# A change to a kernel

A Trainium2 kernel in Tile. Each change is traced through the code before it is run; then its result is given, and at the end why.

## The reference

~~~python
import jax, jax.numpy as jnp
from jax import lax
import numpy as np
D_MODEL = 1024
BATCH = 1
SEQ = 512
DEPTH = 1
CHUNK = 64
CONV_CH = D_MODEL
CONV_WIDTH = 31
SG_WIDTH = D_MODEL
SG_HEADS = 8
SG_HEAD_DIM = SG_WIDTH // SG_HEADS
SG_BLOCK = 128
N_GROUPS = 4
EXPERTS_PER_GROUP = 8
N_EXPERTS = N_GROUPS * EXPERTS_PER_GROUP
TOP_K = 2
D_EXPERT = D_MODEL // 2
EXPERT_BLOCK = 256
IN_COLS = 2 * CONV_CH + 2 * SG_WIDTH + 2 * D_MODEL
EPS = 1e-6
kernel_name = "hybrid_conformer_gmlp_hmoe_block"
def rms_norm(x, g):
    xf = x.astype(jnp.float32)
    y = xf * lax.rsqrt(jnp.mean(xf * xf, axis=-1, keepdims=True) + EPS)
    return (y * g.astype(jnp.float32)).astype(x.dtype)
def layer_norm(x, g, b):
    xf = x.astype(jnp.float32)
    mu = jnp.mean(xf, axis=-1, keepdims=True)
    var = jnp.mean(jnp.square(xf - mu), axis=-1, keepdims=True)
    y = (xf - mu) * lax.rsqrt(var + EPS)
    return (y * g.astype(jnp.float32) + b.astype(jnp.float32)).astype(x.dtype)
def conformer_conv_branch(a, conv_w, conv_b, ln_g, ln_b, w_o, b_o):
    a1, a2 = jnp.split(a, 2, axis=-1)
    a = a1 * jax.nn.sigmoid(a2)
    kern = conv_w[:, None, :]
    y = lax.conv_general_dilated(
        a, kern, window_strides=(1,), padding=[(CONV_WIDTH - 1, 0)],
        dimension_numbers=("NWC", "WIO", "NWC"), feature_group_count=CONV_CH) + conv_b
    y = jax.nn.silu(layer_norm(y, ln_g, ln_b))
    return y @ w_o + b_o
def spatial_gating_branch(z, ln_g, ln_b, w_s, b_s, w_o, b_o):
    z = jax.nn.gelu(z, approximate=False)
    u, v = jnp.split(z, 2, axis=-1)
    v = layer_norm(v, ln_g, ln_b)
    bsz, seq, _ = v.shape
    n_blk = seq // SG_BLOCK
    v = v.reshape(bsz, n_blk, SG_BLOCK, SG_HEADS, SG_HEAD_DIM)
    blk = np.arange(SG_BLOCK) // CHUNK
    mask = jnp.asarray(blk[:, None] >= blk[None, :])
    w = w_s * mask[None].astype(w_s.dtype)
    sv = jnp.einsum("hqk,bnkhc->bnqhc", w, v) + b_s.T[:, :, None]
    s = u * sv.reshape(bsz, seq, SG_WIDTH)
    return s @ w_o + b_o
def hierarchical_moe(h, w_rg, b_rg, w_re, b_re, w_gate, w_up, w_down):
    bsz, seq, d = h.shape
    n_tok = bsz * seq
    xt = h.reshape(n_tok, d)
    g_logits = (xt @ w_rg + b_rg).astype(jnp.float32)
    g_prob = jax.nn.softmax(g_logits, axis=-1)
    g_sel = jnp.argmax(g_logits, axis=-1)
    g_w = jnp.take_along_axis(g_prob, g_sel[:, None], axis=-1)
    e_logits = (xt @ w_re + b_re).astype(jnp.float32).reshape(n_tok, N_GROUPS, EXPERTS_PER_GROUP)
    e_logits = jnp.take_along_axis(e_logits, g_sel[:, None, None], axis=1)[:, 0]
    top_v, top_i = lax.top_k(e_logits, TOP_K)
    e_w = jax.nn.softmax(top_v, axis=-1) * g_w
    expert_id = g_sel[:, None] * EXPERTS_PER_GROUP + top_i
    n_assign = n_tok * TOP_K
    flat_e = expert_id.reshape(-1)
    order = jnp.argsort(flat_e)
    sorted_e = flat_e[order]
    sorted_tok = order // TOP_K
    sorted_w = e_w.reshape(-1)[order]
    counts = jnp.bincount(flat_e, length=N_EXPERTS)
    starts = jnp.cumsum(counts) - counts
    padded = ((counts + EXPERT_BLOCK - 1) // EXPERT_BLOCK) * EXPERT_BLOCK
    pad_ends = jnp.cumsum(padded)
    pad_starts = pad_ends - padded
    dest = pad_starts[sorted_e] + jnp.arange(n_assign) - starts[sorted_e]
    n_blocks = -(-n_assign // EXPERT_BLOCK) + N_EXPERTS
    cap = n_blocks * EXPERT_BLOCK
    x_pad = jnp.zeros((cap, d), h.dtype).at[dest].set(xt[sorted_tok])
    block_e = jnp.minimum(
        jnp.searchsorted(pad_ends, jnp.arange(n_blocks) * EXPERT_BLOCK, side="right"), N_EXPERTS - 1)
    def run_block(args):
        xb, e = args
        return (jax.nn.silu(xb @ w_gate[e]) * (xb @ w_up[e])) @ w_down[e]
    y_pad = lax.map(run_block, (x_pad.reshape(n_blocks, EXPERT_BLOCK, d), block_e)).reshape(cap, d)
    y = y_pad[dest] * sorted_w[:, None].astype(h.dtype)
    out = jnp.zeros((n_tok, d), h.dtype).at[sorted_tok].add(y)
    return out.reshape(bsz, seq, d)
def setup_inputs(seed: int = 0) -> dict:
    key = jax.random.key(seed)
    ks = jax.random.split(key, 28)
    L, D = DEPTH, D_MODEL
    nrm = lambda k, shape, s: jax.random.normal(k, shape, jnp.float32) * s
    return {
        "x": nrm(ks[0], (BATCH, SEQ, D), 1.0),
        "norm_mix_g": 1.0 + nrm(ks[1], (L, D), 0.02),
        "w_in": nrm(ks[2], (L, D, IN_COLS), D ** -0.5),
        "b_in": nrm(ks[3], (L, IN_COLS), 0.02),
        "conv_w": nrm(ks[4], (L, CONV_WIDTH, CONV_CH), CONV_WIDTH ** -0.5),
        "conv_b": nrm(ks[5], (L, CONV_CH), 0.02),
        "conv_ln_g": 1.0 + nrm(ks[6], (L, CONV_CH), 0.02),
        "conv_ln_b": nrm(ks[7], (L, CONV_CH), 0.02),
        "w_conv_out": nrm(ks[8], (L, CONV_CH, D), CONV_CH ** -0.5),
        "b_conv_out": nrm(ks[9], (L, D), 0.02),
        "sg_ln_g": 1.0 + nrm(ks[10], (L, SG_WIDTH), 0.02),
        "sg_ln_b": nrm(ks[11], (L, SG_WIDTH), 0.02),
        "w_sg": nrm(ks[12], (L, SG_HEADS, SG_BLOCK, SG_BLOCK), SG_BLOCK ** -0.5),
        "b_sg": 1.0 + nrm(ks[13], (L, SG_HEADS, SG_BLOCK), 0.02),
        "w_sg_out": nrm(ks[14], (L, SG_WIDTH, D), SG_WIDTH ** -0.5),
        "b_sg_out": nrm(ks[15], (L, D), 0.02),
        "w_out": nrm(ks[16], (L, D, D), D ** -0.5),
        "b_out": nrm(ks[17], (L, D), 0.02),
        "norm_ffn_g": 1.0 + nrm(ks[18], (L, D), 0.02),
        "w_router_group": nrm(ks[19], (L, D, N_GROUPS), D ** -0.5),
        "b_router_group": nrm(ks[20], (L, N_GROUPS), 0.01),
        "w_router_expert": nrm(ks[21], (L, D, N_EXPERTS), D ** -0.5),
        "b_router_expert": nrm(ks[22], (L, N_EXPERTS), 0.01),
        "w_expert_gate": nrm(ks[23], (L, N_EXPERTS, D, D_EXPERT), D ** -0.5),
        "w_expert_up": nrm(ks[24], (L, N_EXPERTS, D, D_EXPERT), D ** -0.5),
        "w_expert_down": nrm(ks[25], (L, N_EXPERTS, D_EXPERT, D), D_EXPERT ** -0.5),
        "norm_final_g": 1.0 + nrm(ks[26], (D,), 0.02),
    }
def reference(x, norm_mix_g, w_in, b_in, conv_w, conv_b, conv_ln_g, conv_ln_b, w_conv_out, b_conv_out,
              sg_ln_g, sg_ln_b, w_sg, b_sg, w_sg_out, b_sg_out, w_out, b_out, norm_ffn_g,
              w_router_group, b_router_group, w_router_expert, b_router_expert,
              w_expert_gate, w_expert_up, w_expert_down, norm_final_g):
    for l in range(DEPTH):
        h = rms_norm(x, norm_mix_g[l])
        proj = h @ w_in[l] + b_in[l]
        a, z, gate_logits = jnp.split(proj, [2 * CONV_CH, 2 * CONV_CH + 2 * SG_WIDTH], axis=-1)
        y_a = conformer_conv_branch(a, conv_w[l], conv_b[l], conv_ln_g[l], conv_ln_b[l],
                                    w_conv_out[l], b_conv_out[l])
        y_b = spatial_gating_branch(z, sg_ln_g[l], sg_ln_b[l], w_sg[l], b_sg[l],
                                    w_sg_out[l], b_sg_out[l])
        g_a, g_b = jnp.split(jax.nn.sigmoid(gate_logits), 2, axis=-1)
        x = x + (g_a * y_a + g_b * y_b) @ w_out[l] + b_out[l]
        h = rms_norm(x, norm_ffn_g[l])
        x = x + hierarchical_moe(h, w_router_group[l], b_router_group[l], w_router_expert[l],
                                 b_router_expert[l], w_expert_gate[l], w_expert_up[l], w_expert_down[l])
    return rms_norm(x, norm_final_g)
_drawn_inputs = setup_inputs
def setup_inputs(seed=0):
    import zlib
    import numpy as np
    out = dict(_drawn_inputs(seed))
    spreads = {}
    factors = {'conv_ln_g': 17.69,
     'conv_ln_b': 19.413,
     'b_conv_out': 13.057,
     'sg_ln_g': 23.862,
     'sg_ln_b': 22.137,
     'b_sg': 21.276,
     'b_router_group': 34.952,
     'b_router_expert': 23.284,
     'norm_final_g': 7.834,
     'conv_b': 2.85,
     'b_sg_out': 8.0,
     'b_out': 7.282,
     'norm_ffn_g': 6.158}
    for name, (base, spread) in spreads.items():
        noise = np.random.default_rng([zlib.crc32(name.encode()), seed]).standard_normal(out[name].shape)
        drawn = base * np.exp(spread * noise) if base else spread * noise
        out[name] = __import__('jax').numpy.asarray(drawn.astype(out[name].dtype))
    for name, factor in factors.items():
        out[name] = (out[name] * factor).astype(out[name].dtype)
    return out
~~~

## The kernel

This version passes the check below. Parts that the changes do not touch are left out, as marked.

~~~python
from contextlib import ExitStack
import numpy as np
import concourse.bass as bass
import concourse.tile as tile
from concourse import mybir
F32 = mybir.dt.float32
FR = mybir.dt.float32r
I32 = mybir.dt.int32
F16 = mybir.dt.float16
AF = mybir.ActivationFunctionType
ALU = mybir.AluOpType
AX = mybir.AxisListType
PSUM = bass.MemoryType.PSUM
DRAM = bass.MemoryType.DRAM
# ... lines 15 to 23 stand in the diff
EPS = 1e-6
PAD = CW - 1
BIG = 1.0e30
(V_BA1, V_BA2, V_BU, V_BGB, V_BGA, V_BCO, V_BSO, V_CB, V_CG, V_CBB, V_SG, V_SB) = range(12)
R_GM, R_BV, R_GF, R_BO, R_GN, R_BS, R_BR = (0, 1024, 2048, 3072, 4096, 5120, 6144)
ROWS = 6144 + 36
def pack(x, norm_mix_g, w_in, b_in, conv_w, conv_b, conv_ln_g, conv_ln_b, w_conv_out, b_conv_out,
         sg_ln_g, sg_ln_b, w_sg, b_sg, w_sg_out, b_sg_out, w_out, b_out, norm_ffn_g,
         w_router_group, b_router_group, w_router_expert, b_router_expert,
         w_expert_gate, w_expert_up, w_expert_down, norm_final_g):
    a = {k: np.asarray(v) for k, v in locals().items()}
    f = np.float32
    win = a["w_in"][0].reshape(KT, 128, 6, 8, 128).transpose(2, 3, 1, 0, 4)
    def proj(w):
        return w[0].reshape(KT, 128, 8, 128).transpose(2, 1, 0, 3)
    def chunk(t0, t1):
        return np.concatenate([t0, t1], axis=2).reshape(128, 2048)
    wco, wso = proj(a["w_conv_out"]), proj(a["w_sg_out"])
    ch = [chunk(win[0, j], win[1, j]) for j in range(8)]
    tok = lambda w: [w.reshape(KT, 128, D)[kh * 4:kh * 4 + 4, :, c * 512:c * 512 + 512].transpose(1, 0, 2).reshape(128, 2048)
                     for c in range(2) for kh in range(2)]
    ch += tok(a["w_in"][0][:, 3 * D:4 * D])
    ch += [chunk(win[2, 2 * j], win[2, 2 * j + 1]) for j in range(4)]
    for s, w in ((5, wso), (4, wco)):
        for j in range(4):
            ch.append(chunk(win[s, 2 * j], win[s, 2 * j + 1]))
            ch.append(chunk(w[2 * j], w[2 * j + 1]))
    ch += tok(a["w_out"][0])
    bi = a["b_in"][0].reshape(6, 8, 128)
    vec = lambda n: a[n][0].reshape(8, 128)
    vs = [bi[0], bi[1], bi[2], bi[5], bi[4], vec("b_conv_out"), vec("b_sg_out"), vec("conv_b"),
          vec("conv_ln_g"), vec("conv_ln_b"), vec("sg_ln_g"), vec("sg_ln_b")]
    cw = a["conv_w"][0].reshape(CW, 8, 128).transpose(2, 1, 0)[:, DJ].reshape(128, len(DJ) * CW)
    cz = np.concatenate([a["conv_w"][0][::-1], np.zeros((1, D), f)]).reshape(8, 4, 8, 4, 32)
    cp = np.stack([cz[:, :, j] for j in PJ]).transpose(2, 4, 0, 3, 1).reshape(128, len(PJ) * 32)
    wr = np.concatenate([a["w_router_group"][0], a["w_router_expert"][0]], axis=1)
    wr = wr.reshape(KT, 128, 36).transpose(1, 0, 2).reshape(128, KT * 36)
    cst = np.concatenate([np.stack(vs).transpose(2, 0, 1).reshape(128, 96), cw, cp, wr], axis=1)
    rows = np.concatenate([a["norm_mix_g"][0], bi[3].reshape(-1), a["norm_ffn_g"][0], a["b_out"][0],
                           a["norm_final_g"], a["b_sg"][0].reshape(-1), a["b_router_group"][0],
# ... lines 64 to 70 left out
def body(tc, nc, d, out, dbg=None):
# ... lines 72 to 85 left out
    h2d = ddr.tile([T, D], F32, name="h2d")
    yd = ddr.tile([2 * T, D], F32, name="yd")
    yo = ddr.tile([2 * T, D], F32, name="yo")
# ... lines 89 to 95 left out
    def rowb(c0, n):
        return bass.AP(tensor=rows.tensor, offset=rows.offset + c0, ap=[[0, 128], [1, n]])
# ... lines 98 to 120 left out
        if he is None:
            act.activation(HI[i], src, AF.Copy)
        else:
            for e, a, b in he:
                if e is act:
                    act.activation(HI[i][:, a:b], src[:, a:b], AF.Copy)
                else:
                    e.tensor_copy(HI[i][:, a:b], src[:, a:b])
        n = 2048 - np_
        h = HI[i].bitcast(F32)
        if n:
            dve.tensor_tensor(LO[i][:, :n], src[:, :n], h[:, :n], ALU.subtract)
        if np_:
            pool.tensor_tensor(LO[i][:, n:], src[:, n:], h[:, n:], ALU.subtract)
    def split(i, np_=1024, he=None):
        if i < NCH:
            split_into(i, F[i], np_, he)
    def w3(i):
        r = lambda t: t.rearrange("p (k c) -> p k c", k=4 if 8 <= i < 12 or i >= 32 else KT)
        return r(HI[i]), r(LO[i])
    xs = big.tile([128, NB, D], F32, name="xs", tag="st")
    gr = tmp.tile([1, D], F32, name="gr", tag="wg", bufs=1)
    sp.dma_start(xs[:, 0], x[:128])
    act.dma_start(gr, rows[:, R_GM:R_GM + D])
    sp.dma_start(xs[:, 1], x[128:256])
    stage(0)
    for b in range(2, NB):
        sp.dma_start(xs[:, b], x[b * 128:(b + 1) * 128])
    sp.dma_start(cs, cst)
    stage(1)
    dve.memset(eps, EPS)
    vali = keep.tile([128, 8], F32, name="vali")
    slot = keep.tile([128, 128], F32, name="slot")
    i8 = keep.tile([128, NOV], F32, name="i8")
    for t_, pat, base, mul in ((vali, [[128, 8]], 1, 1), (slot, [[1, 128]], 0, 0), (i8, [[1, NOV]], 0, 0)):
        pool.iota(t_, pattern=pat, base=base, channel_multiplier=mul, allow_small_or_imprecise_dtypes=True)
    dve.tensor_scalar(ident, slot, 1.0, vali[:, 0:1], ALU.add, ALU.is_equal)
    desc = keep.tile([128, NE], F32, name="desc")
    pool.iota(desc, pattern=[[-1, NE]], base=NE, channel_multiplier=0, allow_small_or_imprecise_dtypes=True)
# ... lines 160 to 174 stand in the diff
    dve.tensor_scalar(qt4, vali[:, 0:1], 32.5, None, ALU.is_ge)
    for q in (64.5, 96.5):
        dve.scalar_tensor_tensor(qt4, vali[:, 0:1], q, qt4, ALU.is_ge, ALU.add)
    gp = [aux(), aux()]
    for hf in range(2):
        pe.matmul(gp[hf], ones[:1], gr[:, hf * 512:hf * 512 + 512], start=True, stop=True)
    sel = keep.tile([128, 32], F32, name="sel")
    dve.tensor_tensor(sel, ident[:, :32], ident[:, 32:64], ALU.add)
    for q in (64, 96):
        dve.tensor_tensor(sel, sel, ident[:, q:q + 32], ALU.add)
    tri16 = keep.tile([128, 128], F16, name="tri16")
    ones16 = keep.tile([128, 128], F16, name="ones16")
    ecol = keep.tile([NE, 128], F16, name="ecol")
    dve.tensor_scalar(ecol, slot[:NE], 0.0, vali[:NE, 0:1], ALU.mult, ALU.add)
    dve.tensor_scalar(tri16, slot, 1.0, vali[:, 0:1], ALU.add, ALU.is_gt)
    pool.memset(ones16, 1.0)
    st = tmp.tile([128, 3 * NB + 1], F32, name="st1", tag="st1", bufs=1)
    act.activation(st[:, 3 * NB:], eps, AF.Sqrt)
    def pair(name, dt=FR):
        return [big.tile([128, KT, T], dt, name=f"{name}{q}", tag="st") for q in range(2)]
    hT = pair("hT")
    cA, cY = pair("cv", F32)
    def evac_hl(hi, lo, p):
        act.activation(hi, p, AF.Copy)
        dve.tensor_tensor(lo, p, hi.bitcast(F32), ALU.subtract)
    def head_a(b):
        sq = tmp.tile([128, D], F32, name="sq", tag="bv", bufs=1)
        act.activation(sq, xs[:, b], AF.Square, accum_out=st[:, b:b + 1])
        rsqrt(st[:, NB + b:NB + b + 1], st[:, b:b + 1], st[:, 2 * NB + b:2 * NB + b + 1], 1.0 / D)
    def head_s(b, hs=(0, 1)):
        for hf in hs:
            xx = xs[:, b, hf * 512:hf * 512 + 512]
            dve.scalar_tensor_tensor(xx, xx, st[:, NB + b:NB + b + 1], gp[hf], ALU.mult, ALU.mult)
    def head_b(b, mid=None):
        for hf in range(2):
            if hf and mid:
                mid()
            p = acc()
            for k in range(4):
# ... lines 214 to 273 left out
    def conv_shift(j):
        xv = CT[j][0]
        for q in range(4):
            for g in range(4):
                sp.dma_start(xv[q * 32:q * 32 + 32, g, 28 + q:540], cA[g * 32:g * 32 + 32, j, :T - q])
# ... lines 279 to 286 left out
    def taps(j):
        def tap(s_):
            def f():
# ... lines 290 to 292 left out
                else:
                    dve.scalar_tensor_tensor(cY[:, j, s_:], cA[:, j, :T - s_], cw(j, t), cY[:, j, s_:],
# ... lines 295 to 303 left out
    def mm_tok(p, hi, lo, mv, b, kh):
        n = 0
        bs = slice(b * 128, (b + 1) * 128)
# ... lines 307 to 313 left out
    def unit_a(i):
# ... lines 315 to 317 left out
        if i == 0:
            def part(b, n, w, m):
                bs = slice(b * 256, (b + 1) * 256)
# ... lines 321 to 342 left out
        sg = tmp.tile([128, T], F32, name="sg", tag="sg")
# ... lines 344 to 391 left out
    def unit_u(i):
# ... lines 393 to 396 left out
        for q in range(2):
# ... lines 398 to 402 left out
            u = tmp.tile([128, T], F32, name="u", tag="sg")
# ... lines 404 to 421 left out
    def unit_g(i, vb):
        hi, lo = w3(i)
        pre(i)
        for q in range(2):
# ... lines 426 to 431 left out
            SG[j] = tmp.tile([128, T], F32, name="sgt", tag="sgt")
            act.activation(SG[j], p, AF.Sigmoid, bias=vec(vb, j))
    def unit_yb(i):
# ... lines 435 to 438 left out
        if i == 17:
            S["mB"] = keep.tile([128, KT, T], F32, name="mB", tag="X")
# ... lines 441 to 446 left out
    def unit_ya(i):
        hi, lo = w3(i)
        pre(i)
        if i == 25:
            S["m"] = [[t[:, q] for q in range(2)] for t in
                      (big.tile([128, 2, KT, T // 2], FR, name=f"mT{g}", tag="st") for g in range(2))]
        for q in range(2):
# ... lines 454 to 456 left out
            m = tmp.tile([128, T], F32, name="m", tag="s1")
# ... lines 458 to 461 left out
    def colsum(src):
# ... lines 463 to 466 left out
        q = tmp.tile([128, T], F32, name="cs", tag="s1")
# ... lines 468 to 483 left out
    def conv_ln_z():
        p = colsum2(S["q"])
        r = tmp.tile([128, 2, T], F32, name="crs", tag="bv", bufs=1)
# ... lines 487 to 524 left out
    for c in range(4):
        cs_ = slice(c * 256, c * 256 + 256)
# ... lines 527 to 539 left out
    def bc(t, n):
        return t.unsqueeze(len(t.shape)).to_broadcast(list(t.shape) + [n])
# ... lines 542 to 547 left out
    lgp, tab = acc(), acc()
    tabT = tab[:NE, 128:256]
# ... lines 550 to 579 left out
    def route_norm(b):
        bs = slice(b, b + 1)
        dve.tensor_reduce(sr[:, 0, bs], ss[:, b], AX.X, ALU.add)
        rsqrt(sr[:, 1, bs], sr[:, 0, bs], sr[:, 2, bs], 1.0 / D)
    def route_sel(b):
        bs = slice(b, b + 1)
# ... lines 586 to 591 left out
        dve.scalar_tensor_tensor(k4, gl, gmx[:, bs], desc[:, :NG], ALU.is_equal, ALU.mult)
# ... lines 593 to 597 left out
        dve.scalar_tensor_tensor(t[2], t[1], v8[:, 0:1], desc, ALU.is_ge, ALU.add)
# ... lines 599 to 601 left out
        dve.tensor_scalar(S16[:, b], t[2], w8[:, 1:2], None, ALU.is_ge)
        for j in range(2):
            dve.tensor_scalar(A[:, j, b], t[2], w8[:, j:j + 1], None, ALU.is_equal)
        if b + 1 < NB:
            dve.tensor_tensor(P16[:, b + 1], P16[:, b], S16[:, b], ALU.add)
        vb = vali.rearrange("p (j b) -> p j b", j=2)[:, :, b]
        dve.tensor_tensor(ov, A[:, :, b], bc(vb, NE), ALU.mult)
    def route_rank(b):
        t, ov, oh = scratch(b)
        p = acc()
        pe.matmul(p[:, :NE], tri16, S16[:, b], start=True, stop=False)
        pe.matmul(p[:, :NE], ones16, P16[:, b], start=False, stop=True)
        for j in range(2):
            r = rk[:, j * NB + b:j * NB + b + 1]
            dve.scalar_tensor_tensor(t[3], A[:, j, b], 1.0, p[:, :NE], ALU.mult, ALU.mult, accum_out=r)
        for j in range(2):
            r = rk[:, j * NB + b:j * NB + b + 1]
            dve.tensor_scalar(oh[:, j], slot, r, None, ALU.is_equal)
    def route_tab(b):
        t, ov, oh = scratch(b)
        for j in range(2):
            pe.matmul(tab[:, :NS], oh[:, j], ov[:, j, :NS], start=b + j == 0, stop=b + j == NB, skip_group_check=True)
            pe.matmul(tabT, ov[:, j], oh[:, j], start=False, stop=b + j == NB, skip_group_check=True)
    def h2_out(b):
        h2[b] = m1.tile([128, D], F32, name=f"h2{b}", tag="ysb", bufs=2)
        act.activation(h2[b], X2[:, b], AF.Copy, scale=sr[:, 1, b:b + 1])
        pool.dma_start(h2d[b * 128:(b + 1) * 128], h2[b])
    steps = [(0, kh, b) for kh in range(2) for b in range(NB)] + [(1, kh, b) for b in range(NB) for kh in range(2)]
    split(34, 1024)
    for n, (c, kh, b) in enumerate(steps):
        out_mm(c, kh, b)
        if n == NB - 1:
            split(35, 1024)
        done = lambda lag, cs_: n >= lag and steps[n - lag][1] and steps[n - lag][0] in cs_
        for lag, f in ((1, out_tr), (2, out_logits)):
            if done(lag, (0, 1)):
                f(steps[n - lag][0], steps[n - lag][2])
        for lag, f in ((1, route_norm), (2, h2_out), (2, route_sel), (4, route_rank), (5, route_tab)):
            if done(lag, (1,)):
# ... lines 641 to 662 stand in the diff
        tag_of[k] = f"w{t}"
        return m2.tile([128, 4096], F32, name=f"w{k}", tag=f"w{t}")
    lay = sorted(range(NSLOT), key=lambda k: SLOTS[k])
    W0 = {k: wtile(k, SLOTS[k]) for k in lay if SLOTS[k] < 7}
    XG = [m2.tile([128, D], F32, name=f"xg{q}", tag=f"xg{q}") for q in range(2)]
    pads = [m2.tile([128, DE], F32, name=f"pad{q}", tag=q) for q in ("sg", "h")]
    for q in ("hh", "hl"):
        m2.tile([128, DE], F32, name=f"room{q}", tag=q)
    W0.update({k: wtile(k, SLOTS[k]) for k in lay if SLOTS[k] >= 7})
    inflight, scattered = [], []
    after = mybir.DependencyInfo(mybir.DependencyClass.Sync, mybir.DependencyReason.DATA)
    def throttle(ins):
        inflight.append(ins)
        if len(inflight) > DEEP:
            tc.add_manual_dep(ins.ins, inflight[-1 - DEEP].ins.name, after, reason="loads in turn")
    def piece():
        k = nld[0]
        if k >= len(loads) or (loads[k][0] == "Y" and not scattered):
            return
        nld[0] += 1
        n, q = loads[k]
        W[n, q] = W0.pop(k) if k in W0 else wtile(k)
        if n == "late":
            late()
            return
        if n == "Y":
            Y = W[n, q].rearrange("p (b c) -> p b c", b=NB)
            sp.dma_start(Y, yd[q * T:q * T + T].rearrange("(b p) c -> p b c", p=128))
            return
        r = order[n]
        if r < NS:
            throttle(sp.dma_start(W[n, q], wexp[r, q]))
            return
        if r not in EV:
            EV[r] = nc.values_load(eid[0:1, r:r + 1], engines=(mybir.EngineType.SP,), min_val=0, max_val=NE - 1,
                                   skip_runtime_bounds_check_because="an expert's number")
        parts = {(NE - 1, 0): 2, (NE - 1, 1): 4, (NE - 1, 2): 4}.get((n, q), 1)
        v = lambda t: t.rearrange("p (h k) -> p h k", h=1 if q == 2 else 2)
        step = 4096 // parts // (1 if q == 2 else 2)
        for z in range(parts):
            zs = slice(z * step, (z + 1) * step)
            src = wexp[bass.ds(EV[r], 1), q].rearrange("o p (h k) -> p (o h) k", h=1 if q == 2 else 2)
            ins = sp.dma_start(v(W[n, q])[:, :, zs], src[:, :, zs])
            if z == 0:
                throttle(ins)
    for _ in range(3 * NS):
        piece()
    out_tr(1, NB - 1)
    route_norm(NB - 1)
    route_tab(NB - 3)
    out_logits(1, NB - 1)
    h2_out(NB - 1)
    route_rank(NB - 2)
    route_tab(NB - 2)
    for q in range(2):
        pool.memset(XG[q], 0.0)
    route_sel(NB - 1)
    route_rank(NB - 1)
    route_tab(NB - 1)
    fill = [0, 0]
    def sm(shape):
        n = int(np.prod(shape))
        q = 0 if fill[0] + n <= DE else 1
        v = pads[q][:, fill[q]:fill[q] + n]
        fill[q] += n
        if len(shape) > 1:
# ... lines 729 to 740 stand in the diff
    gi, si = kt_([NE], "gi", I32), kt_([NE], "si", I32)
    eid = kt_([NE], "eid", I32)
    def gather(n):
        if n >= NE:
            return
        r = order[n]
        m = cap[r]
# ... lines 748 to 754 stand in the diff
    pe.matmul(pc[:, :NE], ones16, P16[:, NB - 1], start=True, stop=False)
    pe.matmul(pc[:, :NE], ones16, S16[:, NB - 1], start=False, stop=True)
    pe.matmul(pc[:NE, 64:65], P16[:, NB - 1], ones16[:, :1], start=False, stop=False, skip_group_check=True)
    pe.matmul(pc[:NE, 64:65], S16[:, NB - 1], ones16[:, :1], start=False, stop=True, skip_group_check=True)
    krow, kcol, kr, cnt = sm([NE]), sm([1]), kt_([1], "kr"), sm([1])
    dve.tensor_tensor(krow, pc[:, :NE], kre, ALU.add)
    dve.tensor_tensor(kcol[:NE], pc[:NE, 64:65], kce[:NE, 0:1], ALU.add)
    kg = sm([NE])
    dve.scalar_tensor_tensor(kg[:NE], krow[:NE], kcol[:NE], ones[:NE, :NE], ALU.is_gt, ALU.mult, accum_out=kr[:NE])
    Pm = sm([NE // 2]).bitcast(F16)[:NE]
    dve.tensor_scalar(Pm, slot[:NE, :NE], kr[:NE], None, ALU.is_equal)
    pq = acc()
    pe.matmul(pq[:, :NE], ecol, Pm, start=True, stop=True)
    dve.tensor_scalar(eid, pq[:, :NE], -1.0, None, ALU.add)
    tT = sm([3, 64]).rearrange("p a b -> p (a b)").bitcast(F16).rearrange("p (q s) -> p q s", q=3)[:NE]
    act.activation(tT[:, 0], tabT, AF.Copy)
    for q in (2, 4):
# ... lines 772 to 785 stand in the diff
        gather(q)
    E, XT = {}, {}
    def x_tr(n):
        if n >= NE:
            return
        m = rows_(order[n])
        xg = XG[n % len(XG)]
        XT[n] = xT = m1.tile([128, KT, m], F32, name="xT", tag=("xh", "xl")[n % 2])
        nb = max(1, m * KT // 512)
        kb = KT // nb
        for hf in range(nb):
            p = aux()
            for k in range(kb):
                kk = hf * kb + k
                pe.transpose(p[:, k * m:(k + 1) * m], xg[:m, kk * 128:(kk + 1) * 128], ident[:m, :m])
            pv = p[:, :kb * m].rearrange("p (k t) -> p k t", k=kb)
            ks = slice(hf * kb, hf * kb + kb)
# ... lines 803 to 809 stand in the diff
            E[n]["g"], E[n]["u"] = (p[64:128, :256 if tiny else DE], p[:64, :256 if tiny else DE]) if small else (p, acc())
        w = W[n, c].rearrange("p (q k f) -> p q k f", q=2, k=4)
        for kk in range(4):
            kt = c * 4 + kk
            if tiny:
                for i in range(4):
                    f = i % 2 * 256
                    pe.matmul(E[n]["p"][i * 32:i * 32 + 32, :256], XT[n][:, kt], w[:, 1 - i // 2, kk, f:f + 256],
                              start=kt == 0, stop=kt == KT - 1, skip_group_check=True)
                continue
            for q in range(2):
                pe.matmul(E[n]["gu"[q]], XT[n][:, kt], w[:, q, kk], start=kt == 0, stop=kt == KT - 1,
                          skip_group_check=True)
    def glu(n):
        m = max(64, rows_(order[n]))
        fw = 256 if order[n] >= NMID else DE
        s_ = m2.tile([128, DE], F32, name="sg", tag="sg")[:m, :fw]
        act.activation(s_, E[n]["g"], AF.Silu)
        E[n]["h"] = h = m2.tile([128, DE], F32, name="h", tag="h")[:m, :fw]
        if n == NE - 1:
            dve.scalar_tensor_tensor(h, s_, LT["ws"][:m], E[n]["u"], ALU.mult, ALU.mult)
        else:
            dve.tensor_tensor(h, s_, E[n]["u"], ALU.mult)
    def h_tr(n):
        m = max(64, rows_(order[n]))
        nk = 2 if order[n] >= NMID else 4
        p = acc()
        for k in range(nk):
            pe.transpose(p[:, k * m:(k + 1) * m], E[n]["h"][:, k * 128:(k + 1) * 128], ident[:m, :m])
        hh = m2.tile([128, nk, m], F32, name="hh", tag="hh")
        act.activation(hh, p[:, :nk * m].rearrange("p (k t) -> p k t", k=nk), AF.Copy)
        E[n]["hT"] = hh
    ydh = yd.rearrange("t (h c) -> (t h) c", h=2)
    def down_mm(n, y, first=True):
        w = W[n, 2].rearrange("p (k f) -> p k f", k=4)
        for kt in range(4):
            for hf in range(2):
                pe.matmul(y[hf], E[n]["hT"][:, kt], w[:, kt, hf * 512:hf * 512 + 512], start=first and kt == 0,
                          stop=kt == 3, skip_group_check=True)
    ydq = yd.rearrange("t (h c) -> (t h) c", h=4)
    def down_tiny(n):
        r = order[n]
        w = W[n, 2].rearrange("p (k f) -> p k f", k=4)
        p = acc()
        for kt in range(4):
            f = kt // 2 * 32
            for i in range(4):
                pe.matmul(p[i * 32:i * 32 + 32, :256], E[n]["hT"][:, kt % 2, f:f + 32], w[:, kt, i * 256:i * 256 + 256],
                          start=kt == 0, stop=kt == 3, skip_group_check=True)
        ysb = m1.tile([128, 256], F32, name="ysb", tag="ysb", bufs=2)
        act.activation(ysb, p[:, :256], AF.Copy)
# ... lines 861 to 867 stand in the diff
        p = acc()
        y = [p[:64], p[64:]] if small else [p, acc()]
        if n >= NE - NLATE:
            late_down(n, y)
            return
        down_mm(n, y)
        ysb = m1.tile([128, 512 if small else D], F32, name="ysb", tag="ysb", bufs=2)
        if small:
            act.activation(ysb, p, AF.Copy)
        else:
            act.activation(ysb[:, :512], y[0], AF.Copy)
            dve.tensor_copy(ysb[:, 512:], y[1])
        r = order[n]
        m = 64 + cap[r] if small else cap[r]
        pool.indirect_dma_start(out=ydh if small else yd,
                                out_offset=bass.IndirectOffsetOnAxis(ap=si[:m, r:r + 1], axis=0),
                                in_=ysb[:m], in_offset=None, bounds_check=(4 if small else 2) * T - 1, oob_is_err=False)
    wt, fs = kt_([4, NB], "wt"), kt_([3, NB], "fs")
    ge, gs = kt_([NB, NG], "ge"), kt_([NB], "gs")
    LT = {"ws": kt_([1], "ws")}
    f1, same = kt_([3], "f1"), m2.tile([128, 128], F32, name="same", tag="hl")
    sv, so = kt_([2, 2], "sv"), kt_([1], "so", I32)
# ... lines 890 to 896 stand in the diff
        dve.tensor_copy(cnt[:NE], pc[:NE, 64:65])
        dve.tensor_scalar(cc, slot[:NE], 0.0, cnt[:NE], ALU.mult, ALU.add)
        pe.matmul(pq[:, NE:2 * NE], cc, Pm, start=True, stop=True)
        dve.tensor_tensor(krow, pq[:, NE:2 * NE], capr, ALU.subtract)
        dve.tensor_reduce(mx, krow, AX.X, ALU.max)
        dve.tensor_scalar(over, mx, 0.0, None, ALU.is_gt)
        dve.tensor_tensor(ge, LG[:, :, :NG], bc(gmx, NG), ALU.subtract)
        act.activation(ge, ge, AF.Exp)
        dve.tensor_reduce(gs, ge, AX.X, ALU.add)
        dve.reciprocal(gs, gs)
        dve.tensor_tensor(wt[:, 0], V8[:, :, 1], V8[:, :, 0], ALU.subtract)
        act.activation(wt[:, 0], wt[:, 0], AF.Exp)
        dve.tensor_scalar(wt[:, 1], wt[:, 0], 1.0, None, ALU.add)
        dve.reciprocal(wt[:, 1], wt[:, 1])
        dve.tensor_tensor(wt[:, 2], wt[:, 1], gs, ALU.mult)
        dve.tensor_tensor(wt[:, 3], wt[:, 2], wt[:, 0], ALU.mult)
        dve.tensor_tensor(same.rearrange("p (q s) -> p q s", q=2), ident[:, :64].unsqueeze(1).to_broadcast([128, 2, 64]),
                          ident[:, 64:].unsqueeze(1).to_broadcast([128, 2, 64]), ALU.add)
    def late():
        t = W["late", 0]
        LT["gnb"] = t[:, :D]
        sp.dma_start(LT["gnb"], rowb(R_GN, D))
        LT["oh"] = t[:, D:D + T]
        LT["wr"] = t[:, 2 * D:3 * D].rearrange("p (j t) -> p j t", j=2)
        LT["io"], LT["tm"] = t[:, 3 * D:3 * D + T], t[:, 3 * D + T:]
        LT["o1"], LT["ot"] = LT["wr"][:, 1], LT["wr"][:, 0, :256].rearrange("p (b s) -> p b s", b=NB)
        pool.iota(LT["io"], pattern=[[1, T]], base=0, channel_multiplier=0, allow_small_or_imprecise_dtypes=True)
    def late_rows(j):
        p = aux()
        for b in range(NB):
            dg = LT["tm"][:, b * 128:b * 128 + 128]
            dve.tensor_scalar(dg, ident, wt[:, 2 + j, b:b + 1], None, ALU.mult)
            pe.matmul(p[:, b * 128:b * 128 + 128], ones, dg, start=True, stop=True)
        act.activation(LT["wr"][:, j], p, AF.Copy)
    def late_oh(q):
        last = q == 1
        oh = LT["tm"] if last else LT["oh"]
        tm = LT["o1"] if last else LT["tm"]
        dve.scalar_tensor_tensor(oh, LT["io"], sv[:, q, 0:1], LT["wr"][:, 0], ALU.is_equal, ALU.mult)
# ... lines 936 to 945 left out
    def late_down(n, y):
        if n == NE - NLATE:
# ... lines 948 to 951 left out
        h = slice(0, 64) if n == NE - NLATE else slice(64, 128)
# ... lines 953 to 971 left out
    for _ in range(NSLOT - 3 * NS):
# ... lines 973 to 975 left out
    for n in range(NE - 1):
# ... lines 977 to 984 left out
        if n == NE - NLATE:
# ... lines 986 to 991 left out
    while nld[0] < len(loads):
# ... lines 993 to 1019 left out
    finish_b(O, (0,))
    glu(NE - 1)
    finish_b(O, (1, 2, 3))
    for b in range(3):
        late_x(b)
    h_tr(NE - 1)
    late_x(3)
    act.activation(f1[:, 0:1], eps, AF.Sqrt)
    down_mm(NE - 1, y, False)
    o31 = m1.tile([128, DE], F32, name="o31", tag="ysb", bufs=2)
    act.activation(o31, p, AF.Square, accum_out=f1[:, 0:1])
    q = aux()
    pe.matmul(q[:, 0:1], same, f1[:, 0:1], start=True, stop=True)
    rsqrt(f1[:, 1:2], q[:, 0:1], f1[:, 2:3], 1.0 / D)
    dve.scalar_tensor_tensor(o31, p, f1[:, 1:2], LT["tm"], ALU.mult, ALU.mult)
    pool.indirect_dma_start(out=out.rearrange("t (h c) -> (t h) c", h=2),
                            out_offset=bass.IndirectOffsetOnAxis(ap=so, axis=0), in_=o31, in_offset=None,
                            bounds_check=2 * T - 1, oob_is_err=False)
    def overflow():
        p = acc()
        down_mm(NE - 1, [p[:64], p[64:]])
        y1 = m1.tile([128, DE], F32, name="y1", tag="ysb", bufs=2)
        dve.tensor_copy(y1, p)
        for b in range(NB):
            late_add([LT["o1"][:64], LT["o1"][64:]], [y1[:64], y1[64:]], b)
        kept = [tag_of[loads.index(q)] for q in (("late", 0), (NE - 1, 2))]
        free = [f"w{t}" for t in SLOTS if f"w{t}" not in kept]
        z = m2.tile([128, DE], F32, name="z", tag=free[0])
        pool.memset(z, 0.0)
        zero_rows(yo, z)
        fill[:] = [0, 0]
        pads[:] = [m2.tile([128, DE], F32, name=f"opad{q}", tag=q) for q in ("sg", "h")]
        pn = acc()
        for b in range(NB):
            pe.matmul(pn[:NE, :128], S16[:, b], ones16, start=b == 0, stop=b == NB - 1)
        n16 = m2.tile([128, 2, 128], F16, name="n16", tag="hl")
        nv = n16[:NE, 0]
        ce, cd, ov = sm([1])[:NE], sm([NE // 2]).bitcast(F16)[:NE], sm([128])[:NE]
        dve.tensor_scalar(ce, kr[:NE], NBIG - 0.5, 64.0, ALU.is_lt, ALU.mult)
# ... lines 1059 to 1064 stand in the diff
        dve.tensor_scalar(nv, ov, 0.0, None, ALU.is_gt)
        for c in (128.0, 256.0, 384.0):
            dve.scalar_tensor_tensor(nv, ov, c, nv, ALU.is_gt, ALU.add)
        pb = acc()
        pe.matmul(pb[:, :NE + 1], nv, tri16[:NE, :NE + 1], start=True, stop=True)
        pe.matmul(pb[:, 64:64 + NE], ones16[:NE], cd, start=True, stop=True)
        base, capb = sm([NE + 1]), sm([NE])
        dve.tensor_copy(base, pb[:, :NE + 1])
        dve.tensor_copy(capb, pb[:, 64:64 + NE])
        rb, rm, ob, t8, ro = sm([8]), sm([8]), sm([8]), sm([8]), sm([8])
        Aq = A.rearrange("p j b e -> p (j b) e")
        pa = m1.tile([128, NOV, NE], F32, name="pa", tag="xh")
        dve.tensor_tensor(pa[:, :8], Aq, capb.unsqueeze(1).to_broadcast([128, 8, NE]), ALU.mult)
        dve.tensor_reduce(ro, pa[:, :8], AX.X, ALU.add)
        dve.tensor_tensor(ro, rk, ro, ALU.subtract)
        dve.tensor_scalar(rb, ro, 0.0, None, ALU.is_ge)
        for c in (128.0, 256.0, 384.0):
            dve.scalar_tensor_tensor(rb, ro, c, rb, ALU.is_ge, ALU.add)
        dve.scalar_tensor_tensor(rm, rb, -128.0, ro, ALU.mult, ALU.add)
        dve.tensor_scalar(rm, rm, 128.0, None, ALU.add)
        dve.tensor_tensor(pa[:, :8], Aq, base[:, :NE].unsqueeze(1).to_broadcast([128, 8, NE]), ALU.mult)
        dve.tensor_reduce(ob, pa[:, :8], AX.X, ALU.add)
        dve.scalar_tensor_tensor(ob, rb, -1.0, ob, ALU.add, ALU.add)
        dve.tensor_scalar(t8, rb, 0.0, -1000.0, ALU.is_equal, ALU.mult)
        dve.tensor_tensor(ob, ob, t8, ALU.add)
        oh2 = m1.tile([128, 8, 128], F16, name="oh2", tag="xl")
        dve.tensor_tensor(oh2, slot.unsqueeze(1).to_broadcast([128, 8, 128]), bc(rm, 128), ALU.is_equal)
        ov2 = n16[:, 1, :8 * NOV].rearrange("p (q i) -> p q i", q=8)
        o2 = sm([8, NOV])
        dve.tensor_tensor(o2, i8.unsqueeze(1).to_broadcast([128, 8, NOV]), bc(ob, NOV), ALU.is_equal)
        dve.tensor_tensor(ov2, o2, bc(vali, NOV), ALU.mult)
        p2 = acc()
        for q in range(8):
            pe.matmul(p2[:, :NOV], oh2[:, q], ov2[:, q], start=q == 0, stop=q == 7)
        gi2, si2 = kt_([NOV], "gi2", I32), kt_([NOV], "si2", I32)
        slots(p2[:, :NOV], NOV, gi2, si2)
        ei = sm([NOV])
        dve.tensor_tensor(pa, base[:, 1:].unsqueeze(1).to_broadcast([128, NOV, NE]), bc(i8, NE), ALU.is_le)
        dve.tensor_reduce(ei, pa, AX.X, ALU.add)
        dve.tensor_scalar(ei, ei, float(NE - 1), None, ALU.min)
        wi, wf, p1 = kt_([3, NOV], "wi", I32), sm([NOV]), sm([1])
        dve.tensor_scalar(p1, vali[:, 0:1], -1.0, None, ALU.add)
# ... lines 1107 to 1115 left out
        for i in range(NOV):
# ... lines 1117 to 1120 left out
            pool.indirect_dma_start(out=xg, out_offset=None, in_=h2d,
                                    in_offset=bass.IndirectOffsetOnAxis(ap=gi2[:, i:i + 1], axis=0),
                                    bounds_check=T - 1, oob_is_err=False)
            xT = m1.tile([128, KT, 128], F32, name="xTo", tag="xh")
            for hf in range(2):
# ... lines 1126 to 1129 left out
                ks = slice(hf * 4, hf * 4 + 4)
# ... lines 1131 to 1151 left out
            pool.indirect_dma_start(out=yo, out_offset=bass.IndirectOffsetOnAxis(ap=si2[:, i:i + 1], axis=0),
                                    in_=ysb, in_offset=None, bounds_check=2 * T - 1, oob_is_err=False)
# ... lines 1154 to 1158 left out
        for j in range(2):
            sp.dma_start(Yo[j].rearrange("p (b c) -> p b c", b=NB), yo[j * T:j * T + T].rearrange("(b p) c -> p b c", p=128))
# ... lines 1161 to 1171 left out
def kernel(**inputs):
# ... lines 1173 to 1178 left out
    out = nc.dram_tensor("out", [T, D], F32, kind="ExternalOutput").ap()
# ... lines 1180 to 1182 left out
    return r.results[0]["out"].reshape(1, T, D)
~~~

## The check

Each version is built for the chip and then run in the instruction-level simulator with its race detector on. The run must end, and the outputs must be finite and agree with the reference within bounds. A version can fail by a data race, a semaphore race, a deadlock, NaN or inf, wrong values, a read of memory that it has not written, or a refusal by the build. The simulator fills memory that was never written with NaN and refuses most reads of bytes that still belong to an earlier tile. Tile gives a tile its slot at its first write; tiles of one tag take their slots in the order in which the code first writes them, while other ready work may be reordered; a deadlock over slots is found when the kernel is built.

## Change 1, to the kernel above

~~~diff
--- before.py
+++ after.py
@@ -15,9 +15,9 @@
 T, D, NB, KT, H, CW = 512, 1024, 4, 8, 8, 31
 NE, NG, EPG, DE = 32, 4, 8, 512
 NCH = 36
-NS, NBIG, DEEP, NLATE, LATE_AT = 2, 8, 2, 3, -16
-NOV, NMID = 14, 18
-ORDER = "tsb" * 6 + "t" * 8 + "s" * 4
+NS, NBIG, DEEP, NLATE, LATE_AT = 3, 8, 2, 3, -16
+NOV, NMID = 15, 18
+ORDER = "tsb" * 5 + "t" * 9 + "s" * 5
 PJ = (2, 4, 6)
 DJ = [j for j in range(8) if j not in PJ]
 CN = 96 + CW * len(DJ) + 32 * len(PJ)
@@ -160,15 +160,16 @@
     dve.tensor_scalar(desc, desc, 1.0 / 64, None, ALU.mult)
     kre, kce, hf01 = (keep.tile([128, n], F32, name=q) for q, n in (("kre", NE), ("kce", 2), ("hf01", 1)))
     dve.tensor_copy(kre, desc)
-    dve.tensor_scalar(kre[:, :NS], desc[:, :NS], 4096.0, None, ALU.add)
+    dve.tensor_scalar(kre[:, :NS], desc[:, :NS], 65536.0, None, ALU.mult)
     dve.tensor_scalar(kce[:, 0:1], vali[:, 0:1], -1.0 / 64, (NE + 1) / 64.0, ALU.mult, ALU.add)
-    dve.tensor_scalar(kce[:, 1:2], vali[:, 0:1], NS + 0.5, 4096.0, ALU.is_le, ALU.mult)
-    dve.tensor_tensor(kce[:, 0:1], kce[:, 0:1], kce[:, 1:2], ALU.add)
+    dve.tensor_scalar(kce[:, 1:2], vali[:, 0:1], NS + 0.5, 65535.0, ALU.is_le, ALU.mult)
+    dve.scalar_tensor_tensor(kce[:, 0:1], kce[:, 0:1], kce[:, 1:2], kce[:, 0:1], ALU.mult, ALU.add)
     dve.tensor_scalar(hf01, vali[:, 0:1], 64.5, None, ALU.is_ge)
     ones = keep.tile([128, 128], F32, name="ones")
     pool.memset(ones, 1.0)
     capr = keep.tile([128, NE], F32, name="capr")
-    pool.memset(capr[:, :NBIG], 128.0)
+    pool.memset(capr[:, :NS], 64.0)
+    pool.memset(capr[:, NS:NBIG], 128.0)
     pool.memset(capr[:, NBIG:NMID], 64.0)
     pool.memset(capr[:, NMID:], 32.0)
     qt4 = keep.tile([128, 1], F32, name="qt4")
@@ -641,22 +642,24 @@
                 f(steps[n - lag][2])
     mq.close()
     m2 = es.enter_context(tc.tile_pool(name="m2", bufs=1, reuse_waits="tile"))
-    cap = [128] * NS + [min(128 if r < NBIG else 64 if r < NMID else 32, 2 * T // (r - NS + 1)) for r in range(NS, NE)]
+    cap = [64] * NS + [min(128 if r < NBIG else 64 if r < NMID else 32, 2 * T // (r - NS + 1)) for r in range(NS, NE)]
     order, left = list(range(NS)), {"b": list(range(NS, NBIG)), "s": list(range(NBIG, NMID)), "t": list(range(NMID, NE))}
     for c in ORDER:
         order.append(left[c].pop(0))
-    rows_ = lambda r: 128 if r < NBIG else 64 if r < NMID else 32
-    loads = [(0, 0), (0, 1), (1, 0), (1, 1), (0, 2), (1, 2), (2, 0), (2, 1)]
-    for n in range(3, NE):
+    rows_ = lambda r: 64 if r < NS else 128 if r < NBIG else 64 if r < NMID else 32
+    loads = [(0, 0), (0, 1), (1, 0), (1, 1), (0, 2), (2, 0), (2, 1), (1, 2), (2, 2), (3, 0), (3, 1)]
+    for n in range(4, NE):
         loads += [(n, 0), (n, 1), (n - 1, 2)]
     loads = loads[:-3] + [(NE - 2, 2), ("Y", 0), ("Y", 1)] + [(NE - 1, q) for q in range(3)]
     loads.insert(LATE_AT, ("late", 0))
     SLOTS = (1, 3, 4, 5, 8, 0, 6, 7, 2)
     NSLOT = len(SLOTS)
     W, EV, nld = {}, {}, [0]
-    rot, tag_of = [SLOTS[k] for k in (0, 1, 2, 3, 4, 6, 7, 5, 8)], {}
+    rot, tag_of = list(SLOTS[:-1]), {}
     def wtile(k, t=None):
         if t is None:
+            if k == NSLOT + 10:
+                rot.insert(0, SLOTS[-1])
             t = rot.pop(0)
             if k >= len(loads) or loads[k][0] != "late":
                 rot.append(t)
@@ -729,12 +732,12 @@
             names = "abcd"[:len(shape)]
             v = v.rearrange(f"p ({' '.join(names)}) -> p {' '.join(names)}", **dict(zip(names, shape)))
         return v
-    def slots(p, n, gi_, si_):
+    def slots(p, n, gi_, si_, o=0):
         tb = sm([3, n])
         dve.tensor_scalar(tb[:, 0], p, 0.0, 8192.0, ALU.is_equal, ALU.mult)
         dve.scalar_tensor_tensor(tb[:, 1], p, -1.0, tb[:, 0], ALU.add, ALU.add)
         dve.tensor_scalar(tb[:, 2], tb[:, 1], float(T), -float(T), ALU.is_ge, ALU.mult)
-        dve.tensor_tensor(gi_, tb[:, 1], tb[:, 2], ALU.add)
+        dve.tensor_tensor(gi_, tb[:, 1, o:], tb[:, 2, o:], ALU.add)
         if si_ is not None:
             dve.tensor_copy(si_, tb[:, 1])
         return tb[:, 1]
@@ -748,7 +751,7 @@
         pool.indirect_dma_start(out=XG[n % len(XG)][:m], out_offset=None, in_=h2d,
                                 in_offset=bass.IndirectOffsetOnAxis(ap=gi[:m, r:r + 1], axis=0),
                                 bounds_check=T - 1, oob_is_err=False)
-    slots(tab[:, :NS], NS, gi[:, :NS], si[:, :NS])
+    slots(tab[:, :NS], NS, gi[:, :NS], None)
     gather(0)
     gather(1)
     pc = acc()
@@ -772,14 +775,15 @@
         dve.tensor_copy(tT[:, q // 2].rearrange("p (a b) -> p a b", a=q),
                         tabT[:, :128 // q].unsqueeze(1).to_broadcast([NE, q, 128 // q]))
     pt = acc()
-    pe.matmul(pt[:, :NBIG], tT[:, 0], Pm[:, :NBIG], start=True, stop=True)
+    pe.matmul(pt[:, NS:NBIG], tT[:, 0], Pm[:, NS:NBIG], start=True, stop=True)
+    pe.matmul(pt[:, :NS], tT[:, 1], Pm[:, :NS], start=True, stop=True)
     pe.matmul(pt[:, NBIG:NMID], tT[:, 1], Pm[:, NBIG:NMID], start=True, stop=True)
     pe.matmul(pt[:, NMID:NE], tT[:, 2], Pm[:, NMID:], start=True, stop=True)
     cc = sm([64]).bitcast(F16)[:NE]
-    tb1 = slots(pt[:, NS:NE], NE - NS, gi[:, NS:], None)
-    dve.tensor_copy(si[:, NS:NBIG], tb1[:, :NBIG - NS])
-    dve.tensor_scalar(si[:, NBIG:NMID], tb1[:, NBIG - NS:NMID - NS], 2.0, hf01, ALU.mult, ALU.add)
-    dve.tensor_scalar(si[:, NMID:], tb1[:, NMID - NS:], 4.0, qt4, ALU.mult, ALU.add)
+    tb1 = slots(pt[:, :NE], NE, gi[:, NS:], None, NS)
+    dve.tensor_copy(si[:, NS:NBIG], tb1[:, NS:NBIG])
+    for c0, c1, mul, off in ((0, NS, 2.0, hf01), (NBIG, NMID, 2.0, hf01), (NMID, NE, 4.0, qt4)):
+        dve.tensor_scalar(si[:, c0:c1], tb1[:, c0:c1], mul, off, ALU.mult, ALU.add)
     XG += [m1.tile([128, D], F32, name=f"xg{2 + q}", tag=t) for q, t in enumerate(("gfb", "rbo"))]
     for q in (2, 3):
         pool.memset(XG[q], 0.0)
@@ -803,7 +807,7 @@
             dve.tensor_tensor(xT[:, ks], pv, bc(gfp[:, ks], m), ALU.mult)
         gather(n + len(XG))
     def up(n, c):
-        small, tiny = order[n] >= NBIG, order[n] >= NMID
+        small, tiny = rows_(order[n]) < 128, order[n] >= NMID
         if c == 0:
             E[n] = {}
             p = E[n]["p"] = acc()
@@ -861,7 +865,7 @@
         pool.indirect_dma_start(out=ydq, out_offset=bass.IndirectOffsetOnAxis(ap=si[:, r:r + 1], axis=0),
                                 in_=ysb, in_offset=None, bounds_check=8 * T - 1, oob_is_err=False)
     def down(n):
-        small = order[n] >= NBIG
+        small = rows_(order[n]) < 128
         if order[n] >= NMID:
             down_tiny(n)
             return
@@ -890,7 +894,7 @@
     mx, over = kt_([1], "mx"), kt_([1], "over", I32)
     def route_rest():
         for q in range(NLATE):
-            r, h = order[NE - NLATE + q] - NS, (slice(0, 64), slice(64, 128), slice(0, 128))[q]
+            r, h = order[NE - NLATE + q], (slice(0, 64), slice(64, 128), slice(0, 128))[q]
             dve.tensor_copy(sv[h, q // 2, 0:1], tb1[h, r:r + 1])
         dve.tensor_scalar(sv[:, :, 1], sv[:, :, 0], -float(T), None, ALU.add)
         dve.tensor_scalar(so, gi[:, order[-1]:order[-1] + 1], 2.0, hf01, ALU.mult, ALU.add)
@@ -1059,6 +1063,8 @@
         t1 = sm([1])[:NE]
         dve.tensor_scalar(t1, kr[:NE], NMID - 0.5, 32.0, ALU.is_lt, ALU.mult)
         dve.tensor_tensor(ce, ce, t1, ALU.add)
+        dve.tensor_scalar(t1, kr[:NE], NS - 0.5, -64.0, ALU.is_lt, ALU.mult)
+        dve.tensor_tensor(ce, ce, t1, ALU.add)
         dve.tensor_scalar(ce, ce, 32.0, None, ALU.add)
         dve.tensor_scalar(cd, ident[:NE, :NE], ce, None, ALU.mult)
         dve.tensor_scalar(ov, pn[:NE, :128], ce, None, ALU.subtract)
~~~

### Trace

1. Hunks, in the diff's order.
 - Constants: `NS` 2→3, `NOV` 14→15, new `ORDER`.
 - `kre`/`kce`: the additive 4096 becomes a scale by 65536. `capr` becomes four memset slices.
 - `cap`, `rows_`, `loads`, `rot`, `wtile`: capacity 64 for ranks 0..2, load list, tags `w0`..`w8`.
 - `slots` gains `o`. The first call drops its `si` part.
 - `pt`: four matmuls into one PSUM tile. `gi`/`si` column ranges change.
 - `up`/`down`: `small` comes from `rows_`.
 - `route_rest`: index into `tb1`.
 - `overflow`: `ce` gets a −64 term.

2. `ORDER`. "tsb"*5 + "t"*9 + "s"*5 holds t=14, s=10, b=5. The lists hold t 18..31 (14), s 8..17 (10), b 3..7 (5). With three static entries, `order` has 32. The last three are ranks 15, 16, 17, all "s", as `late_down` needs with its 64-row halves.

3. Do static ranks equal expert numbers? This matters because `gi[:, :NS]` comes from `tab` by expert while `si[:, :NS]` now comes from `pt` by rank.
 - `desc` is (32−c)/64, so `kre[:, :3]` is 32768, 31744, 30720.
 - A token selects an expert at most once, so a count is at most 512. The gap of 1024 cannot be crossed, and other experts stay below 513.
 - Ranks 0, 1, 2 are therefore experts 0, 1, 2 for any counts.

4. Does the column side match bit for bit? `kce[:, 0:1]` starts as (32−p)/64. For p<3, `kce[:, 1:2]` is 65535 and the new instruction forms x·65535 + x. For p=1 the product is 2031585/64; its numerator is below 2^24, so it is exact, and the sum is 31744. For p≥3 the product is 0 and x stays. Adding integer counts is exact, so a strict `is_gt` never counts an expert against itself. Closed by the arithmetic.

5. `capr` is written over [0:3], [3:8], [8:18], [18:32] with no gap. `route_rest` subtracts it from counts by rank, so a static count above 64 raises `over`.

6. `pt`. `tT[:, 0]` is 128 slots, `tT[:, 1]` is the first 64 twice, `tT[:, 2]` the first 32 four times.
 - Columns 0..2 use `tT[:, 1]`, 3..7 use `tT[:, 0]`, then 8..17 and 18..31. All 32 are written before `slots(pt[:, :NE], ...)` reads them.
 - Could one `start=True` spoil another group in the bank? Each group is a single matmul on its own columns. The Trainium skill (PSUM) says the flag clears bits over the bank and quadrants, not data, so finished columns keep their values.
 - `Pm` now starts at `sm` float 9+32+1+1+32 = 75, byte 300; `Pm[:, NS:NBIG]` starts at byte 306 within the pad. F16 needs an even address under the skill's SBUF alignment rule. Legal.

7. `slots` with `o=NS`: `tb` is [128,3,32]; `tb[:, 1, 3:]` has 29 columns and `gi[:, NS:]` has 29. The first call has n=3, o=0. `tb1` now has all 32 ranks, and `tb1[:, NS:NBIG]` and the loop cover 0..3, 3..8, 8..18, 18..32 of `si`. `route_rest` drops `- NS` accordingly, so `tb1[h, r:r+1]` is the right rank.
 - An empty slot becomes 8191; doubled it exceeds `4*T-1`, so the scatter skips it. For `gi` it is 7679, above `T-1`.

8. Pad space: 9+32+1+1+32+16+192+64+96 = 443 floats in `pads[0]`, below 512, so no view moves to the other pad. In `overflow` the printed views come to 1+16+128+1+33+32+40+120+45+15+15+1 = 447, also below 512. `ov2` takes 8·15=120 of 128 columns. `pa` is 1920 bytes per partition in tag `xh`, which already holds 4096.

9. Static experts as small ones. `rows_` is 64, so `x_tr` gives nb=1, kb=8 and one 512-column transpose tile. `gather` fills `XG[:64]` from `gi[:64, r]`, matching the 64 rows read.
 - `up` puts gate in `p[64:128]` and up in `p[:64]`, separate quadrants, so their two starts do not clear each other.
 - `h_tr` has m=64, nk=4. `down` fills `p[:64]` and `p[64:]`, scatters 64+64 rows through `ydh`; `si` = 2·tb1 + `hf01` picks the same halves. `glu` uses m=64 and the full 512 width. Consistent.
 - `order[2]` is now static expert 2; column 2 of `gi` is written by the first `slots`, and `XG[2]` is cleared before `gather(2)`.

10. Load list. Entries 0..8 are the nine static tiles, exactly `range(3 * NS)`=9 pieces; the later `range(NSLOT - 3 * NS)` is empty. From k=11 up to "late", (n,0) is at 3n−1 as before; total 99 with "late" at 82.

11. Tags by hand, `rot`=[1,3,4,5,8,0,6,7].
 - k=9 (3,0) takes w1 from (0,0); k=10 w3 from (0,1); k=11 w4 from (1,0); k=12 w5 from (1,1); k=13 w8 from (0,2).
 - k=14 takes w0 from (2,0), k=15 w6 from (2,1), k=16 w7 from (1,2).
 - k=17 (6,0) takes w1 from (3,0), k=18 w3 from (3,1).
 - k=19 inserts tag 2: w2 from (2,2). Then the cycle is nine long: k=20 takes w4 from (4,0), k=28 w2 from (5,2).
 - k=82 "late" takes w2 and does not return it; k=91 then reuses k=83's tag.

12. Can `throttle` close a cycle with a slot wait? Load i waits for throttled load i−2, so the throttle closes no cycle if a replaced tile's readers need no load after its replacer. For k=17 the readers are `up(3, 0)`, fed by k=9. For k=19 they are `down(2)`, needing k=5, 6, 8. For k=16, `down(1)` needs k=2, 3, 7. All lower. The old rotation made the same pairs: k=17 replaced (3,0), k=18 (3,1), k=19 (2,2), k=14 (2,0), k=16 (1,2), though from other indices. So the left-out loop meets the same releases.

13. Do three extra early loads wait on later work? w6, w7 and w2 lie in `m2`, opened after `mq.close()`; the work traced next names other tiles. A static load does not read `eid`. No backward wait appears.

14. PSUM `acc()` demand falls for the static experts: one tile for `up` and one for `down`, not two each. The left-out loop body is unseen, but only the boundary n=2→3 gives a new neighbour pair (small then tiny), and it asks for less than big then tiny.

15. `overflow` capacities: static 64+32−64+32=64, big 128, mid 64, tiny 32; equal to `capr`. Does `NOV`=15 suffice? Fourteen tiny overflows force 29 experts to at least 33 each, 957, leaving 67: one static expert at 65 fits, giving 15. With two static overflows (130) at most 27 experts reach 33, hence 12+2. The bound holds.

16. Weighing. No fault was found. The riskiest new access is the static scatter, pairing `gi` by expert with `si` by rank; the 65536 scaling of `kre`/`kce` fixes rank to expert number and closes it. The next risk, tag reuse, closes at `if k == NSLOT + 10`, which restores the old replacement pairs. Residual doubt sits in the left-out loop. The forecast is a pass.

Verdict before the run: it passes the check (chance of passing: 86 in 100).

### Result

The version passed the check. It also gave the right result on a Trainium2 chip.

## Why change 1 passed

A near version gave wrong values:

~~~text
output 0 (1, 512, 1024): relative error 2.313e-01 (under 2e-2 is asked for); farthest at (0, 478, 238): -18.74527931213379 for 25.46084976196289
~~~

From that version to this one:

~~~diff
--- before.py
+++ after.py
@@ -161,8 +161,8 @@
     kre, kce, hf01 = (keep.tile([128, n], F32, name=q) for q, n in (("kre", NE), ("kce", 2), ("hf01", 1)))
     dve.tensor_copy(kre, desc)
-    dve.tensor_scalar(kre[:, :NS], desc[:, :NS], 4096.0, None, ALU.add)
+    dve.tensor_scalar(kre[:, :NS], desc[:, :NS], 65536.0, None, ALU.mult)
     dve.tensor_scalar(kce[:, 0:1], vali[:, 0:1], -1.0 / 64, (NE + 1) / 64.0, ALU.mult, ALU.add)
-    dve.tensor_scalar(kce[:, 1:2], vali[:, 0:1], NS + 0.5, 4096.0, ALU.is_le, ALU.mult)
-    dve.tensor_tensor(kce[:, 0:1], kce[:, 0:1], kce[:, 1:2], ALU.add)
+    dve.tensor_scalar(kce[:, 1:2], vali[:, 0:1], NS + 0.5, 65535.0, ALU.is_le, ALU.mult)
+    dve.scalar_tensor_tensor(kce[:, 0:1], kce[:, 0:1], kce[:, 1:2], kce[:, 0:1], ALU.mult, ALU.add)
     dve.tensor_scalar(hf01, vali[:, 0:1], 64.5, None, ALU.is_ge)
     ones = keep.tile([128, 128], F32, name="ones")
~~~

The riskiest pairing is the static scatter. For ranks 0, 1 and 2 the weights come from `wexp[r, q]` and the gather list from `slots(tab[:, :NS], NS, gi[:, :NS], None)`, both by expert number. The scatter list `si[:, 0:NS]` comes from `pt`, whose columns `Pm` orders by sorted key. Rows go home only if rank equals expert number.

The new keys ensure it: 32768, 31744 and 30720, 1024 apart, while a count is at most 512, so no counts can swap them. `kce` gives the same exact values on the column side.

The near version added 4096 instead. Its static keys were 4096 + (32−c)/64 + count, so experts 0 to 2 were sorted among themselves by count. Whenever that order is not 0, 1, 2, one expert's rows are scattered to another's token rows. The message, finite with relative error 2.313e-01, fits that, and the only differing lines are the `kre` and `kce` ones. Those lines can change nothing but the order of the three static ranks, so the wrong values show that the order was not 0, 1, 2; the drawn counts are not printed, so which permutation arose is not shown.

The original kernel was safe with 4096: `slots(tab[:, :NS], NS, gi[:, :NS], si[:, :NS])` filled both lists by expert. The deciding rule comes from the code.

The trace in hindsight. The forecast was right. Step 3 decided it: it asked whether static ranks equal expert numbers, because `gi` is filled by expert and `si` by rank, and closed it with the gap of 1024 against a count of at most 512; step 4 matched the column side. Recounted: 31·65535 = 2031585, 99 loads, "late" at 82, 443 and 447 pad floats, 957 + 65 within 1024. Steps 12 and 14 lean on the left-out main loop for slot releases and PSUM demand; the pass settles both for this build and input. Step 15's bound on overflow blocks stands by its arithmetic; no printed run shows the overflow path being taken.

To carry over. When a change fills one index list by sorted rank and leaves its partner list by expert number, check that the sort keys force rank to equal number for every possible count, with key gaps larger than the largest count.
